# A change to a kernel

A Trainium2 kernel in raw Bass. Each change is traced through the code before it is run; then its result is given, and at the end why.

## The inputs

From the reference program:

~~~python
D_MODEL = 1024
BATCH = 1
SEQ = 256
DEPTH = 2
N_A_LAYERS = max(1, DEPTH // 2)
N_B_LAYERS = DEPTH - N_A_LAYERS
D_RNN = 1536
N_RNN_BLOCKS = 16
RNN_BLOCK = D_RNN // N_RNN_BLOCKS
CONV_WIDTH = 4
RGLRU_C = 8.0
D_FF = -(-8 * D_MODEL // (3 * 256)) * 256
N_HEADS = 16
N_KV_GROUPS = 4
HEADS_PER_GROUP = N_HEADS // N_KV_GROUPS
D_QK = 96
D_V = 64
ROPE_DIMS = D_QK // 4
ROPE_THETA = 500000.0
CMP_BLOCK = 32
CMP_STRIDE = 16
CMP_HIDDEN = 256
SEL_BLOCK = 64
SEL_TOPK = 8
WINDOW = 512
Q_BLOCK = 128
N_BRANCH = 3
EPS = 1e-6
N_MIXERS = 2
N_A = (DEPTH + 1) // N_MIXERS
N_B = DEPTH // N_MIXERS
S5_WIDTH = D_MODEL
S5_GROUP = 16
S5_GROUPS = S5_WIDTH // S5_GROUP
S5_STATE = 64
S5_CHUNK = 128
S5_DT_MIN = 1e-3
S5_DT_MAX = 1e-1
N_HEADS_2 = 8
HEAD_DIM = D_MODEL // N_HEADS_2
ATTN_WIDTH = N_HEADS_2 * HEAD_DIM
MOBA_BLOCK = 256
MOBA_TOPK = 3
ROT_DIM = HEAD_DIM // 4
D_FF_2 = 2816
MACARON_WEIGHT = 0.5
_drawn_inputs = setup_inputs
def setup_inputs(seed=0):
    out = dict(first_inputs(seed))
    for name, value in second_inputs(seed + 1).items():
        if name != "x":
            out[name + "_2"] = value
    return out
def setup_inputs(seed=0):
    import zlib
    import numpy as np
    out = dict(_drawn_inputs(seed))
    spreads = {}
    factors = {'norm_g': 3.683,
     'a_conv_b': 3.6,
     'a_b_ra': 8.0,
     'a_b_ix': 8.0,
     'kv_norm_g': 8.0,
     'cmp_pos_k': 8.0,
     'cmp_pos_v': 3.093,
     'b_gate_bias': 8.0,
     'ffn_norm_2': 3.506,
     'mix_norm_2': 5.904,
     's5_a_re_2': 8.0,
     's5_b_re_2': 2.892,
     's5_b_im_2': 2.913,
     's5_c_re_2': 2.963,
     's5_c_im_2': 2.906,
     'moba_q_norm_2': 8.0,
     'moba_k_norm_2': 8.0}
    for name, (base, spread) in spreads.items():
        noise = np.random.default_rng([zlib.crc32(name.encode()), seed]).standard_normal(out[name].shape)
        drawn = base * np.exp(spread * noise) if base else spread * noise
        out[name] = __import__('jax').numpy.asarray(drawn.astype(out[name].dtype))
    for name, factor in factors.items():
        out[name] = (out[name] * factor).astype(out[name].dtype)
    return out
~~~

## The kernel

This version passes the check below. Parts that the changes do not touch are left out, as marked.

~~~python
from contextlib import ExitStack
import numpy as np
import concourse.bass as bass
import concourse.mybir as mybir
ALU = mybir.AluOpType
ACT = mybir.ActivationFunctionType
AX = mybir.AxisListType
F32 = mybir.dt.float32
F32R = mybir.dt.float32r
I32 = mybir.dt.int32
P = 128
T = 256
D = 1024
KT = D // P
# ... lines 15 to 21 left out
GATES_AT = (7, 10, 13, 16)
DECAYS_AT = (8, 13, 15, 18)
RECUR_AT = (8, 13, 16, 18)
GELU_AT = {18: (0, 1), 19: (2,), 22: (3,), 23: (4, 5)}
FINISH_AT = (21, 22, 23)
# ... lines 27 to 32 stand in the diff
CS = 16
NC = (T - CB) // CS + 1
NA_CMASK = 3 * T + P
NA_TAB = NA_CMASK + 2 * NC
MO_TAB = 3 * T + P
# ... lines 38 to 72 left out
HALF = {"w8": 8 * P, "w22": 11 * P, "w12": 6 * P, "q96": 8 * 96, "gate": 8 * 24}
UNIT_MAX = 2 * HALF["w22"]
def layer_plan():
    return [
        dict(kind="rglru", gain="norm_00", scale=1.0),
        dict(kind="ffn", gain="norm_01", scale=1.0),
        dict(kind="nsa", gain="kv", scale=1.0),
        dict(kind="ffn", gain="norm_11", scale=1.0),
        dict(kind="ffn", gain="joint", scale=0.5),
        dict(kind="s5", gain="mix_0", scale=1.0),
        dict(kind="ffn", gain="ffn_01", scale=0.5),
        dict(kind="ffn", gain="ffn_10", scale=0.5),
        dict(kind="moba", gain="mix_1", scale=1.0),
        dict(kind="ffn", gain="ffn_11", scale=0.5),
    ]
UNITS = {
    "rglru": [("w8", 12), ("w12", 8)],
    "ffn": [("w8", 22), ("w22", 8)],
    "nsa": [("q96", 2), ("w8", 1), ("q96", 4), ("w8", 2), ("gate", 1), ("w8", 4), ("w8", 4), ("q96", 8), ("w8", 4)],
    "s5": [("w8", 12)],
    "moba": [("w8", 16)],
}
def number_phases(phases):
    units, at = [], {k: 0 for k in HALF}
    hg = extra = 0
    for n, ph in enumerate(phases):
# ... lines 99 to 112 left out
    for ph in phases:
# ... lines 114 to 116 left out
def two_blocks(nc, ins, out, phases):
    units = number_phases(phases)
    n_halves = 2 * len(units)
    with ExitStack() as ctx:
# ... lines 121 to 143 left out
        hg_hi = sb("hg_hi", [P, KT, T], F32R)
        hg_lo = sb("hg_lo", [P, KT, T], F32R)
# ... lines 146 to 155 left out
        rstd = sb("rstd", [P, T])
# ... lines 157 to 166 left out
        ffn = Region(*region)
        hid = ffn.sb("hid", [P, 2, FT * T], F32R)
        hid_hi, hid_lo = hid[:, 0], hid[:, 1]
        gate_s = ffn.sb("gate_s", [P, 2 * T])
# ... lines 171 to 174 left out
        bank = [nc.alloc_psum_tensor(f"bank{b}", [P, 512], F32) for b in range(8)]
# ... lines 176 to 179 left out
        half_used = sem("half_used")
# ... lines 181 to 185 left out
        h_half = sem("h_half")
        h_written = sem("h_written")
        hghi_made = sem("hghi_made")
        hg_made = sem("hg_made")
# ... lines 190 to 194 left out
        gate_scaled = sem("gate_scaled")
# ... lines 196 to 207 left out
        for ph in phases:
# ... lines 209 to 299 left out
        qk_f = [mo.sb(f"qk_f{i}", [P, 2, T]) for i in range(2)]
# ... lines 301 to 314 left out
        proj_read = sem("proj_read")
# ... lines 316 to 351 left out
        qkf_made = sem("qkf_made")
# ... lines 353 to 360 left out
        for ph in phases:
# ... lines 362 to 395 left out
        for ph in phases:
# ... lines 397 to 429 left out
        s5 = Region(region[0], after_ffn)
        u_s = s5.sb("u_s", [P, KT, T])
# ... lines 432 to 467 left out
        u_made = sem("u_made")
# ... lines 469 to 538 left out
        def _(pool):
# ... lines 540 to 550 left out
            def load_b(kt):
# ... lines 552 to 556 left out
                for part in range(2):
                    for row in range(LC):
                        powers = lp_dram[part, ST * row + 4 * kt:ST * row + 4 * kt + 4, :].rearrange("a n -> (a n)")
                        pool.dma_start(l_rows[32 * row:32 * row + 32, part, :], powers[None, :].broadcast_to([32, 4 * P])).then_inc(b_in, 16)
            def move_weights(ph, slot):
                f = ph["prep"]
                tiles = PREP_TILES[f]
                if slot == 0:
                    pool.wait_ge(half_used, 2 * ph["u0"])
# ... lines 566 to 589 left out
            def sum_squares(norm, ready, scaled=False, after=None):
                if norm >= 1:
                    pool.wait_ge(ms_made, norm)
# ... lines 593 to 633 left out
            def load_tables(ph):
                if ph["u0"]:
                    pool.wait_ge(half_used, 2 * ph["u0"])
# ... lines 637 to 670 left out
            def nsa_phase(ph):
# ... lines 672 to 681 left out
                pool.wait_ge(half_used, half0 + 18)
# ... lines 683 to 685 left out
                pool.wait_ge(half_used, half0 + 36)
# ... lines 687 to 701 left out
            def load_parameters(ph):
                pool.wait_ge(half_used, 2 * ph["u0"])
# ... lines 704 to 716 left out
            def s5_phase(ph):
# ... lines 718 to 725 left out
                pool.wait_ge(half_used, 2 * ph["u0"])
# ... lines 727 to 741 left out
            for ph in phases:
# ... lines 743 to 750 left out
                if ph["tables"]:
                    pool.wait_ge(ms_made, ph["norm"] + 1)
# ... lines 753 to 758 left out
                if not ph["last"]:
                    sum_squares(ph["norm"] + 1, lambda m: pool.wait_ge(h_written, h_count(ph["hw"], m)), ph["next"] == "joint",
                                (lambda m: move_weights(ph, PAIRS + m)) if ph["prep"] is not None else None)
        @block.scalar
        def _(act):
            for i in range(2):
                act.dma_start(h[:, 4 * i:4 * i + 4, :], ins["x"][:, 4 * i:4 * i + 4, :]).then_inc(x_in[i], 16)
            def split_hi(half, it=0):
# ... lines 767 to 774 left out
                if half >= SPLIT:
                    act.wait_ge(half_used, half - SPLIT + 1 + 2 * BODY * it)
                act.activation(w_hi[s][:, 0:n], raw[r][:, c * n:(c + 1) * n], ACT.Copy).then_inc(hi_made, 1)
            def make_hg_hi(gain_name, m):
                act.activation(hg_hi[:, m, :], h[:, m, :], ACT.Copy, scale=gain(gain_name, m)).then_inc(hghi_made, 1)
            def root(norm):
                act.wait_ge(ms_made, norm + 1)
# ... lines 782 to 788 left out
            def joint_root(norm):
                act.wait_ge(ms_made, norm + 1)
# ... lines 791 to 817 left out
            def ffn_phase(ph):
                half0 = 2 * ph["u0"]
                pairs0 = PAIRS * ph["f"]
                def pair(p, it=0):
# ... lines 822 to 826 left out
                    act.wait_ge(gate_scaled, pairs0 + p + 1 + 2 * it)
                    act.activation(silu_s[:, :], gate_s[:, :], ACT.Silu).then_inc(silu_made, 1)
# ... lines 829 to 945 left out
            def nsa_phase(ph):
# ... lines 947 to 952 left out
                def copy_queries(u):
                    act.wait_ge(proj_read, base + 11 + u + 1)
# ... lines 955 to 967 left out
                for j in range(50):
# ... lines 969 to 980 left out
                    if j == 35:
                        for side in range(2):
                            act.wait_ge(half_used, half0 + 28 + 8 * side)
                            act.activation(hid_t[:, side, :], bank[side][0:NG * NC, 0:T], ACT.Gelu_apprx_tanh).then_inc(cmp_gelu, 1)
# ... lines 985 to 1002 left out
            def moba_phase(ph):
                half0 = 2 * ph["u0"]
                att = Attention("moba")
                for j in range(22):
# ... lines 1007 to 1012 left out
                    if j < 16 and j % 2:
                        u = j // 2
                        act.wait_ge(qkf_made, u + 1)
                        if u >= 2:
                            act.wait_ge(qkms_made, u - 1)
                        act.activation(qk_sq[u % 2][:, :, :], qk_f[u % 2][:, :, :], ACT.Square).then_inc(qksq_made, 1)
# ... lines 1019 to 1034 left out
            def s5_table():
# ... lines 1036 to 1041 left out
                act.activation(decay[:, :, 1:CH], mag4[:, :, None].broadcast_to([P, ST, CH - 1]), ACT.Copy).then_inc(table_made, 1)
            def s5_phase(ph):
# ... lines 1044 to 1055 left out
                def hi_of_g(r):
                    if r == 0:
                        act.wait_ge(half_used, half0 + 8)
                    act.wait_ge(g_turned, r + 1)
                    g = u_s[:, 2 * r:2 * r + 2, :]
                    act.activation(g, two(y_bank(r)[:, :]), ACT.Copy).then_inc(g_kept, 1)
                    act.wait_ge(g_kept, r + 1)
                    act.activation(hg_hi[:, 2 * r:2 * r + 2, :], g, ACT.Copy).then_inc(ghi_made, 1)
                def two(x):
                    return x.rearrange("p (a t) -> p a t", a=2)
# ... lines 1066 to 1086 left out
                for mp in range(4):
                    if mp < 3:
                        split(12 + mp, 13 + mp)
                    act.wait_ge(half_used, half0 + 13 + mp)
# ... lines 1091 to 1095 left out
                    act.activation(out_hi[:, 2 * mp:2 * mp + 2, :], u_s[:, 2 * mp:2 * mp + 2, :], ACT.Copy).then_inc(outhi_made, 1)
# ... lines 1097 to 1122 left out
        def _(dve):
# ... lines 1124 to 1131 left out
            def make_hg_lo(gain_name, hg, m):
                dve.wait_ge(hghi_made, KT * hg + m + 1)
                dve.scalar_tensor_tensor(hg_lo[:, m, :], h[:, m, :], gain(gain_name, m),
                                         hg_hi[:, m, :].bitcast(F32), ALU.mult, ALU.subtract).then_inc(hg_made, 1)
            def invert(norm):
                dve.wait_ge(rms_made, norm + 1)
                dve.reciprocal(rstd[:, :], rms[:, :]).then_inc(rstd_made, 1)
                dve.wait_ge(rstd_made, norm + 1)
# ... lines 1140 to 1150 left out
            def twice(row):
                return row[:, None, :].broadcast_to([P, 2, T])
            def two(x):
                return x.rearrange("p (a t) -> p a t", a=2)
            def add_to_h(ph, m, psum):
                dve.scalar_tensor_tensor(h[:, m, :], psum[:, T:2 * T], ph["scale"], h[:, m, :], ALU.mult, ALU.add).then_inc(h_half, 1)
# ... lines 1157 to 1160 left out
            def project(ph, half0, per_tile):
                for m in range(KT):
# ... lines 1163 to 1165 left out
                    dve.wait_ge(half_used, half + per_tile)
# ... lines 1167 to 1193 left out
            def output_weights(kt):
# ... lines 1195 to 1202 left out
                c_re, c_im = (c_raw[:, part, None, :].broadcast_to([P, 2 * POW, P]).rearrange("p t (a n) -> p t a n", a=4) for part in range(2))
                first, second = (w.rearrange("p a t n -> p (a t) n")[:, :, tiles, None].broadcast_to([P, 2 * POW, 4, 32])
# ... lines 1205 to 1210 left out
            def input_weights(kt):
# ... lines 1212 to 1215 left out
                b_re = b_rows[:, 0:1, :].broadcast_to([P, 2, 4 * P])
# ... lines 1217 to 1226 left out
            def angles(r):
# ... lines 1228 to 1232 left out
                at = chunk_starts[:, None, :].broadcast_to(shape)
                whole, high, low = (x[:, tiles, None].broadcast_to(shape) for x in (s5_turn, s5_turn_hi, s5_turn_lo))
# ... lines 1235 to 1242 left out
            def ffn_phase(ph):
                half0 = 2 * ph["u0"]
                pairs0 = PAIRS * ph["f"]
                def pair(p, it=0):
                    half = half0 + 4 * p
                    gate, up = bank[2 * (p % 2)], bank[2 * (p % 2) + 1]
                    nth = pairs0 + p + 1 + 2 * it
                    split_lo(half + SPLIT, it)
                    if p == 0:
                        invert(ph["norm"])
# ... lines 1253 to 1259 stand in the diff
                    dve.tensor_tensor(two(up_s[:, :]), two(up[:, :]), twice(rstd), ALU.mult).then_inc(up_scaled, 1)
                    dve.wait_ge(silu_made, nth)
                    dve.wait_ge(up_scaled, nth)
                    dve.tensor_tensor(hid_f[:, :], up_s[:, :], silu_s[:, :], ALU.mult).then_inc(hidf_made, 1)
# ... lines 1264 to 1323 left out
            def rglru_phase(ph):
# ... lines 1325 to 1361 left out
                for j in range(2 * RT):
# ... lines 1363 to 1367 left out
                    if j < RT and j % 2:
# ... lines 1369 to 1373 left out
                        dve.wait_ge(half_used, half0 + j + 1)
                        dve.tensor_tensor(xb[:, m % (2 * GT):m % (2 * GT) + 2, 4:4 + T], two(bank[m // 2 % 4][:, :]), twice(rstd),
                                          ALU.mult).then_inc(xb_made, 1)
                    if j > RT and j % 2:
                        u = (j - RT) // 2
                        dve.wait_ge(half_used, half0 + j + 1)
# ... lines 1380 to 1404 left out
            def attention(att, at_step):
# ... lines 1406 to 1416 left out
                def factor(n):
# ... lines 1418 to 1428 left out
                    dve.tensor_tensor(p, p, fac_s[n % 2][:, :, None].broadcast_to([P, 4, keys]), ALU.mult).then_inc(prob_made, 1)
# ... lines 1430 to 1449 left out
            def nsa_phase(ph):
                half0 = 2 * ph["u0"]
                base = proj_n["nsa"]
                def blocks(dst, src, rows, col, groups, pos):
                    windows = src[rows].rearrange("p g (n j) -> p g n j", j=CS)
                    n_rows = rows.stop - rows.start
                    for part in range(2):
                        dve.tensor_tensor(
                            dst[rows, CS * part:CS * part + CS, col:col + groups * NC].rearrange("p j (g n) -> p j g n", g=groups),
                            windows[:, :, part:part + NC, :].rearrange("p g n j -> p j g n"),
                            pos[rows, CS * part:CS * part + CS][:, :, None, None].broadcast_to([n_rows, CS, groups, NC]), ALU.add)\
                           .then_inc(blk_made, 1)
                def lo_of_blocks(dst, src, hi, n):
                    dve.wait_ge(blkhi_made, n)
                    dve.tensor_tensor(dst[:, :, :], src[:, :, :], hi[:, :, :].bitcast(F32), ALU.subtract).then_inc(blklo_made, 1)
                targets = {0: kc_raw[0:96, 0:2, :], 1: kc_raw[0:96, 2:4, :], 2: vc_raw[:, :, :],
                           3: ks_s[0:96, 0:2, :], 4: ks_s[0:96, 2:4, :], 5: kw_s[0:96, 0:2, :], 6: kw_s[0:96, 2:4, :]}
                def keep_queries(u):
                    dve.wait_ge(half_used, half0 + 36 + 2 * u + 2)
                    dve.scalar_tensor_tensor(q_s[0:96, 2 * u:2 * u + 2, :], two(bank[NA_Q_BANKS[u]][0:96, :]), 96.0 ** -0.5,
                                             rstd[0:96, None, :].broadcast_to([96, 2, T]), ALU.mult, ALU.mult).then_inc(proj_read, 1)
                def masked_scores(part):
# ... lines 1472 to 1475 left out
                    for b in range(2):
                        for i in range(2):
                            dve.tensor_tensor(score_c[:, b, heads, 0:NC].rearrange("p (g e i) n -> p e g i n", g=2, e=2)[:, :, :, i, :],
                                              turned_c[:, P * (2 * b + i):P * (2 * b + i) + P].rearrange("p (e g n) -> p e g n", e=2, g=2)[:, :, :, 0:NC],
                                              na_tab[:, NA_CMASK + NC * b:NA_CMASK + NC * b + NC][:, None, None, :].broadcast_to([P, 2, 2, NC]),
                                              ALU.add).then_inc(sc_read, 1)
                def compressed_maxima(part):
# ... lines 1483 to 1487 left out
                    dve.tensor_tensor(x, x, top[:, :, :, None].broadcast_to([P, 2, 8, NC]), ALU.subtract).then_inc(sc_ready, 1)
                def compressed_probs(part):
# ... lines 1490 to 1498 left out
                    dve.tensor_tensor(x, x, den[:, :, :, None].broadcast_to([P, 2, 8, NC]), ALU.mult).then_inc(pc_made, 1)
                spills_done(dve, len(PREP_TILES[0]))
                own(dve.memset(kc_raw[:, :, :], 0.0))
                for j in range(50):
                    split_lo(half0 + j + SPLIT)
                    if j == 1:
                        invert(ph["norm"])
                        invert_by_token("nsa")
                    if 2 <= j < 10:
                        dve.wait_ge(hqhi_made, j - 1)
                        dve.scalar_tensor_tensor(hq_lo[:, j - 2, :], h[:, j - 2, :], gain("norm_10", j - 2),
                                                 hq_hi[:, j - 2, :].bitcast(F32), ALU.mult, ALU.subtract).then_inc(hq_made, 1)
                    if j < 14 and j % 2:
# ... lines 1512 to 1519 stand in the diff
                        dst = (v_sel, v_win)[u - 7]
                        for b in range(2):
                            dve.tensor_scalar(dst[:, b, :], bank[NA_V_BANKS[u - 7][b]][:, 0:T], rstd_tok[:, b:b + 1], None, ALU.mult)\
                               .then_inc(proj_read, 1)
                    if j == 7:
                        dve.wait_ge(tabs_in, 32)
                        dve.wait_ge(proj_read, base + 3)
# ... lines 1527 to 1536 left out
                    if j == 19:
                        dve.wait_ge(half_used, half0 + 20)
                        dve.tensor_tensor(gate_f[:, :], bank[4][0:48, 0:T], rstd[0:48, :], ALU.mult).then_inc(logits_scaled, 1)
# ... lines 1540 to 1544 left out
                    if j == 38:
# ... lines 1546 to 1549 left out
                        for m in range(2):
                            for e in range(2):
                                for a in range(2):
                                    at = 2 * NC * e + NC * a
                                    dve.tensor_copy(hv_rep[:, m, 2 * a + e, :].rearrange("p (i n) -> p i n", i=4)[:, :, 0:NC],
                                                    turned_t[:, 1, m, at:at + NC][:, None, :].broadcast_to([P, 4, NC]))\
                                       .then_inc(hid_kept, 1)
                    if j == 40:
# ... lines 1558 to 1563 left out
                        for i in range(4):
                            rows = slice(32 * i, 32 * i + 32)
                            dve.tensor_copy(vc_s[rows, :, i, :], bank[6][rows, 0:NG * 64].rearrange("p (g v) -> p g v", g=NG))\
# ... lines 1567 to 1578 left out
            def moba_phase(ph):
                half0 = 2 * ph["u0"]
                def keep_values(u):
                    dve.wait_ge(half_used, half0 + 18 + 2 * u)
                    for b in range(2):
                        dve.tensor_scalar(v_s[:, b, T * u:T * u + T], bank[MO_V_BANKS[u][b]][:, 0:T], rstd_tok[:, b:b + 1],
                                          None, ALU.mult).then_inc(proj_read, 1)
                for j in range(22):
                    split_lo(half0 + j + SPLIT)
                    if j == 1:
                        invert(ph["norm"])
                        invert_by_token("moba")
                    if j < 16 and j % 2:
                        u = j // 2
# ... lines 1593 to 1599 stand in the diff
                        dve.tensor_scalar(qk_rstd[:, :, 0:8], qk_rstd[:, :, 0:8], float(P) ** -0.5, None, ALU.mult).then_inc(qkrstd_made, 1)
                    if j >= 16 and j % 2:
                        keep_values((j - 16) // 2)
                    if j == 19:
                        dve.wait_ge(tabs_in, 16 * (2 * ("nsa" in sub_n) + 1))
                        for u in range(4):
                            dve.wait_ge(krs_made, u + 1)
                            dve.wait_ge(turned, turn_n["moba"] + 4 + u + 1)
                            k = qk_s[:, 8 + 2 * u:10 + 2 * u, :]
                            dve.tensor_tensor(k, k, two(bank[MO_KR_BANKS[u]][:, :]), ALU.mult).then_inc(k_scaled, 1)
# ... lines 1610 to 1612 left out
                attention(Attention("moba"), {1: lambda: keep_values(3), 3: last_weights})
# ... lines 1614 to 1685 left out
                         dve.tensor_scalar(pc_second[:, 1], p, -1.0, None, ALU.mult)])
            def s5_phase(ph):
                half0 = 2 * ph["u0"]
                def split(a, b):
                    for j in range(a, b):
# ... lines 1691 to 1697 stand in the diff
                    t = [x[:, :, :] for x in rot]
                    z_re, z_im = (b[:, :].rearrange("p (a c) -> p a c", a=8) for b in z_banks(r))
                    h_re, h_im = h_s[r % 2][:, 0], h_s[r % 2][:, 1]
                    def flat(x):
                        return x.rearrange("p a c -> p (a c)")
# ... lines 1703 to 1724 left out
                def lo_of_g(r):
                    dve.wait_ge(ghi_made, r + 1)
                    dve.tensor_tensor(hg_lo[:, 2 * r:2 * r + 2, :], u_s[:, 2 * r:2 * r + 2, :], hg_hi[:, 2 * r:2 * r + 2, :].bitcast(F32),
                                      ALU.subtract).then_inc(glo_made, 1)
                split(0, 2)
                invert(ph["norm"])
# ... lines 1731 to 1747 left out
                for mp in range(4):
                    dve.wait_ge(glu_sig, 2 * mp + 2)
                    uu = u_s[:, 2 * mp:2 * mp + 2, :]
# ... lines 1751 to 1766 left out
            for ph in phases:
                if ph["kind"] == "ffn":
# ... lines 1769 to 1773 left out
                elif ph["kind"] == "moba":
                    moba_phase(ph)
                elif ph["kind"] == "s5":
                    s5_phase(ph)
        @block.tensor
        def _(pe):
            def three_passes(psum, w_hi_ap, w_lo_ap, x_hi_ap, x_lo_ap, first, last, **kw):
                pe.matmul(psum, w_hi_ap, x_hi_ap, start=first, stop=False, **kw)
                pe.matmul(psum, w_hi_ap, x_lo_ap, start=False, stop=False, **kw)
                return pe.matmul(psum, w_lo_ap, x_hi_ap, start=False, stop=last, **kw)
            def wide_passes(psum, w_hi_ap, w_lo_ap, x_pair, first, last):
                pe.matmul(psum[:, :].rearrange("p (a t) -> p a t", a=2), w_hi_ap, x_pair, start=first, stop=False)
                return pe.matmul(psum[:, 0:T], w_lo_ap, x_pair[:, 0, :], start=False, stop=last)
            def weights(half, it=0):
                pe.wait_ge(lo_made, half + 1 + 2 * BODY * it)
                return w_hi[half % SPLIT], w_lo[half % SPLIT]
            def mean_square(norm):
                pe.wait_ge(sumsq_made, norm)
# ... lines 1792 to 1799 left out
            def joint_mean_squares(norm):
                pe.wait_ge(sumg_made, KT - 1)
                pe.matmul(bank[NORM_BANK][:, T:2 * T], ones_d[:, :], sumsq_g[:, :], start=True, stop=True)
                mean_square(norm)
            def from_hg(half, psum, it=0, hg=None, cols=P):
                hi, lo = weights(half, it)
                for k in range(KT):
                    if hg is not None:
                        pe.wait_ge(hg_made, KT * hg + k + 1)
# ... lines 1809 to 1814 stand in the diff
                        pe.wait_ge(h_written, h_count(ph["hw"], m - 2))
                    k = 0
                    for j in range(halves):
                        hi, lo = weights(half0 + m * halves + j)
                        for q in range(per_half):
                            if m == 0:
                                ready(k)
                            last = wide_passes(bank[2 + m % 2], hi[:, q * P:(q + 1) * P], lo[:, q * P:(q + 1) * P],
                                               x[:, :, k, :], k == 0, k == halves * per_half - 1)
                            k += 1
                        last.then_inc(half_used, 1)
            def ffn_phase(ph):
                half0 = 2 * ph["u0"]
                pairs0 = PAIRS * ph["f"]
                def pair(p, it=0):
                    half = half0 + 4 * p
                    for side in range(2):
                        psum = bank[2 * (p % 2) + side]
# ... lines 1833 to 1841 stand in the diff
                    for p in range(PAIRS):
                        pair(p)
                        s5_products(ph, p)
                else:
                    pair(0)
# ... lines 1847 to 1850 left out
                def down(m, it=0):
                    if m >= 2:
                        pe.wait_ge(h_written, h_count(ph["hw"], m - 2) + 2 * it)
                    for j in range(2):
                        half = half1 + 2 * m + j
                        pe.wait_ge(lo_made, half + 1 + 4 * it)
                        hi, lo = w_hi[half % SPLIT], w_lo[half % SPLIT]
                        for q in range(FT // 2):
# ... lines 1859 to 1861 left out
                            last = wide_passes(bank[2 + m % 2], hi[:, q * P:(q + 1) * P], lo[:, q * P:(q + 1) * P],
                                               hid[:, :, k * T:(k + 1) * T], k == 0, k == FT - 1)
                        last.then_inc(half_used, 1)
# ... lines 1865 to 1893 left out
            def rglru_phase(ph):
                half0 = 2 * ph["u0"]
                def gates(g):
# ... lines 1897 to 1902 left out
                    for side in range(2):
                        for m in range(GT):
                            n = side * GT + m
                            psum = bank[5 + n // 2][:, n % 2 * T:(n % 2 + 1) * T]
                            tiles = [(i, k) for i, (k, mm) in enumerate(BD_TILES) if mm == m]
                            for i, k in tiles:
                                last = pe.matmul(psum, gate_w[:, (side * 4 + g) * 7 + i, :], xc[:, slot + k, :],
# ... lines 1910 to 1926 left out
            def mean_square_by_token(norm):
                pe.wait_ge(sumsq_made, norm)
                pe.matmul(bank[NORM_BANK][:, 0:T], ones_d[:, :], sumsq[:, :], start=True, stop=True)
                for b in range(2):
                    last = pe.matmul(bank[NORM_BANK][:, T + b:T + b + 1], sumsq[:, P * b:P * b + P], ones_d[:, 0:1], start=True, stop=True)
                last.then_inc(ms_made, 1)
            def token_major(half, side, psum):
                hi, lo = weights(half)
                for b in range(2):
                    t = slice(P * b, P * b + P)
                    for q in range(KT // 2):
                        k = side * (KT // 2) + q
                        w = slice(q * T, (q + 1) * T)
                        out_ap = psum[b][:, 0:T]
                        pe.matmul(out_ap, hg_hi[:, k, t], hi[:, w], start=k == 0, stop=False)
                        pe.matmul(out_ap, hg_lo[:, k, t], hi[:, w], start=False, stop=False)
                        last = pe.matmul(out_ap, hg_hi[:, k, t], lo[:, w], start=False, stop=k == KT - 1)
                last.then_inc(half_used, 1)
            def attention(att, score, pv, step_waits, after_scores, at_step):
                def scores(n):
# ... lines 1947 to 1952 left out
                    for a, x in enumerate(banks):
                        pe.matmul(x, att.mask_ident, att.mask[:, T - keys:T][:, None, :].broadcast_to([P, per, keys]), start=True, stop=False)
# ... lines 1955 to 1967 left out
                def outputs(job):
# ... lines 1969 to 1972 left out
                    psum = bank[(7, 4)[job % 2]]
                    for i in range(4):
                        last = pv(psum, group, b, i)
# ... lines 1976 to 1989 left out
                        outputs(job - 1)
                    turn(n)
                outputs(att.jobs - 1)
                kept0[0] = kept_at(att, att.steps)
            kept0 = [0]
# ... lines 1995 to 2012 stand in the diff
                    for q in range(KT // 2):
                        k = c * (KT // 2) + q
                        last = three_passes(bank[4][0:48, 0:T], hi[:, 48 * q:48 * q + 48], lo[:, 48 * q:48 * q + 48],
                                            hq_hi[:, k, :], hq_lo[:, k, :], k == 0, k == KT - 1)
                    last.then_inc(half_used, 1)
                for j in range(20, 28):
                    hi, lo = weights(half0 + j)
                    if j == 20:
                        pe.wait_ge(proj_read, base + 11)
                        pe.wait_ge(tabs_in, 32)
                        pe.wait_ge(blklo_made, 1)
                    for q in range(4):
                        tok = 4 * (j - 20) + q
                        w = slice(T * q, T * q + T)
                        last = three_passes(bank[0][0:NG * NC, 0:T], blk_k_hi[0:96, tok, :], blk_k_lo[0:96, tok, :], hi[0:96, w], lo[0:96, w],
                                            tok == 0, tok == CB - 1)
                    last.then_inc(half_used, 1)
# ... lines 2030 to 2034 left out
                for j in range(28, 36):
                    hi, lo = weights(half0 + j)
                    if j == 28:
                        pe.wait_ge(blklo_made, 2)
                    for q in range(4):
                        tok = 4 * (j - 28) + q
                        w = slice(T * q, T * q + T)
                        last = three_passes(bank[1][0:NG * NC, 0:T], blk_v_hi[:, tok, :], blk_v_lo[:, tok, :], hi[:, w], lo[:, w],
                                            tok == 0, tok == CB - 1)
                    last.then_inc(half_used, 1)
                def compressed_rows(part):
                    pe.wait_ge(cmp_kept, 5)
                    pe.wait_ge(proj_read, base + 15 + 4 * part)
# ... lines 2048 to 2070 left out
                def query_half(j):
# ... lines 2072 to 2074 left out
                    if j % 2 == 0 and u >= 4:
                        pe.wait_ge(proj_read, base + 11 + NA_Q_FREED[u] + 1)
                    hi, lo = weights(half0 + j)
                    for k in range(KT):
                        last = three_passes(bank[NA_Q_BANKS[u]][0:96, j % 2 * T:(j % 2 + 1) * T], hi[:, 96 * k:96 * k + 96], lo[:, 96 * k:96 * k + 96],
                                            hq_hi[:, k, :], hq_lo[:, k, :], k == 0, k == KT - 1)
                    last.then_inc(half_used, 1)
                for j in range(36, 50):
# ... lines 2083 to 2087 left out
                    if j == 38:
                        pe.wait_ge(cmp_gelu, 2)
                        for side in range(2):
                            for m in range(2):
                                at = 64 * (2 * side + m)
                                last = pe.transpose(bank[5][:, at:at + NG * NC], hid_t[:, side, P * m:P * m + P],
# ... lines 2094 to 2109 left out
                def pv(psum, group, b, i):
                    out_ap = psum[64 * (i % 2):64 * (i % 2) + 64, P * (i // 2):P * (i // 2) + P]
# ... lines 2112 to 2117 left out
                def step_waits(n):
                    group = att.step(n)[2]
                    pe.wait_ge(turned, turn_n["nsa"] + 4 + 2 * group + 2)
                    if n < 4:
                        pe.wait_ge(mask_kept, 1)
                        pe.wait_ge(proj_read, base + 16 + n)
# ... lines 2124 to 2136 left out
            def moba_phase(ph):
                half0 = 2 * ph["u0"]
                def mean_of_heads(u):
                    pe.wait_ge(qksq_made, u + 1)
                    for c in range(2):
                        for b in range(2):
# ... lines 2143 to 2155 stand in the diff
                def values(u):
                    if u >= 2:
                        pe.wait_ge(proj_read, proj_n["moba"] + 2 * u)
                    for c in range(2):
                        token_major(half0 + 16 + 2 * u + c, c, [bank[i] for i in MO_V_BANKS[u]])
                        if u == c == 0:
                            mean_of_heads(7)
                def key_scales():
                    pe.wait_ge(tabs_in, 16 * (2 * ("nsa" in sub_n) + 1))
                    pe.wait_ge(qkrstd_made, 1)
                    pe.wait_ge(tok_rms_made, tok_n["moba"] + 1)
                    for u in range(4):
                        for c in range(2):
                            for b in range(2):
                                r = qk_rstd[:, b, 8 + 2 * u + c:9 + 2 * u + c].broadcast_to([P, P])
                                last = pe.matmul(bank[MO_KR_BANKS[u]][:, T * c + P * b:T * c + P * b + P], r, att.ident, start=True, stop=True)
                        last.then_inc(krs_made, 1)
                pe.wait_ge(qkf_made, 6)
                values(0)
                values(1)
                pe.wait_ge(qkf_made, 8)
# ... lines 2177 to 2180 left out
                def pv(psum, group, b, i):
                    hd = 4 * group + i
                    job = 2 * group + b
                    for kt in range(b + 1):
                        last = pe.matmul(psum[:, P * i:P * i + P], v_s[:, kt, P * hd:P * hd + P], att.prob_t[job % 2][:, kt, i, :],
# ... lines 2186 to 2192 left out
                def all_values():
                    pe.wait_ge(proj_read, proj_n["moba"] + 8)
                attention(att, score, pv, step_waits, lambda: values(3), {0: all_keys, 1: all_values})
                project(ph, half0 + 24, 1, 8, mo_o,
                        lambda k: pe.wait_ge(o_made, job_n["moba"] + 2 * (k // 4) + 2))
            def s5_phase(ph):
# ... lines 2199 to 2213 left out
                def turn_inputs(r):
                    pe.wait_ge(u_made, r + 1)
# ... lines 2216 to 2218 left out
                    for q in range(4):
                        for step in range(LC):
                            row = LC - 1 - step
                            last = pe.matmul(out[32 * row:32 * row + 32, :, q, :], rows_of(q),
                                             by_chunk(u_s[:, 2 * r:2 * r + 2, :])[:, :, :, step], start=True, stop=True)
# ... lines 2224 to 2248 left out
                def gate_products(i, columns):
                    side, mp = divmod(i, 4)
                    hi, lo = weights(half0 + 8 + i)
                    for mm in columns:
                        m = 2 * mp + mm
                        if side == 0 and mm == columns[0]:
# ... lines 2255 to 2258 left out
                        for kk in range(4):
                            k = 4 * side + kk
                            if mp == 0 and mm == 0 and kk % 2 == 0:
                                pe.wait_ge(glo_made, k // 2 + 1)
                            w = slice((2 * kk + mm) * P, (2 * kk + mm + 1) * P)
                            last = three_passes(bank[GLU_BANKS[m]][:, 0:T], hi[:, w], lo[:, w], hg_hi[:, k, :], hg_lo[:, k, :],
                                                k == 0, k == KT - 1)
                    if columns[-1] == 1:
                        last.then_inc(half_used, 1)
# ... lines 2268 to 2276 stand in the diff
                turn_inputs(0)
                u_half(2, 0)
                chunk_inputs(0)
                turn_inputs(1)
                u_half(2, 1)
                chunk_inputs(1)
                u_half(3, 0)
                turn_inputs(2)
                u_half(3, 1)
# ... lines 2286 to 2306 left out
            for ph in phases:
                if ph["kind"] == "ffn":
# ... lines 2309 to 2313 left out
                elif ph["kind"] == "moba":
                    moba_phase(ph)
                elif ph["kind"] == "s5":
# ... lines 2317 to 2323 left out
def units_cols(w, cols):
    n = w.shape[1]
    return w.reshape(KT, P, n // (2 * cols), 2, cols).transpose(2, 1, 3, 0, 4).reshape(n // (2 * cols), P, 2 * KT * cols)
# ... lines 2327 to 2329 left out
def units_moving(w, cols):
    n = w.shape[1]
    return w.reshape(2, KT // 2, P, n // cols, cols).transpose(3, 2, 0, 1, 4).reshape(n // cols, P, KT * cols)
def gate_up(gate, up):
    return np.stack([units_8(gate), units_8(up)], axis=1).reshape(-1, P, 2 * KT * P)
# ... lines 2335 to 2365 left out
def rows_padded(a, rows=P):
# ... lines 2367 to 2373 left out
def lay_out(i):
# ... lines 2375 to 2433 left out
    def by_row(re, im):
        rows = np.stack([block_pairs(a).reshape(KT, 4, P, 32).transpose(3, 0, 1, 2).reshape(32, KT, 4 * P) for a in (re, im)], axis=2)
# ... lines 2436 to 2451 left out
~~~

## The check

Each version is built for the chip and then run in the instruction-level simulator with its race detector on. The run must end, and the outputs must be finite and agree with the reference within bounds. A version can fail by a data race, a semaphore race, a deadlock, NaN or inf, wrong values, a read of memory that it has not written, or a refusal by the build. The simulator fills memory that was never written with NaN and refuses most reads of bytes that still belong to an earlier tile.

## Change 1, to the kernel above

~~~diff
--- before.py
+++ after.py
@@ -27,6 +27,7 @@
 RAW = 4
 SPLIT = 4
 BODY = 4
+FIRST_BANK = {"ffn": 5, "nsa": 5, "moba": 6, "s5": 3}
 NH = 16
 NG = 4
 CB = 32
@@ -1253,7 +1254,11 @@
                         if ph["joint"]:
                             close_block()
                     dve.wait_ge(half_used, half + 2 + 2 * BODY * it)
-                    dve.tensor_tensor(two(gate_s[:, :]), two(gate[:, :]), twice(rstd), ALU.mult).then_inc(gate_scaled, 1)
+                    if p == 0:
+                        dve.tensor_tensor(gate_s[:, 0:T], gate[:, 0:T], rstd[:, :], ALU.mult)
+                        dve.tensor_tensor(gate_s[:, T:2 * T], bank[FIRST_BANK["ffn"]][:, T:2 * T], rstd[:, :], ALU.mult).then_inc(gate_scaled, 1)
+                    else:
+                        dve.tensor_tensor(two(gate_s[:, :]), two(gate[:, :]), twice(rstd), ALU.mult).then_inc(gate_scaled, 1)
                     split_lo(half + SPLIT + 1, it)
                     split_lo(half + SPLIT + 2, it)
                     dve.wait_ge(half_used, half + 4 + 2 * BODY * it)
@@ -1512,8 +1517,12 @@
                         u = j // 2
                         rows = P if u == 2 else 96
                         dve.wait_ge(half_used, half0 + j + 1)
-                        dve.tensor_tensor(targets[u], two(bank[u % 4][0:rows, :]), rstd[0:rows, None, :].broadcast_to([rows, 2, T]),
-                                          ALU.mult).then_inc(proj_read, 1)
+                        if u == 0:
+                            dve.tensor_tensor(targets[0][:, 0, :], bank[0][0:96, 0:T], rstd[0:96, :], ALU.mult)
+                            dve.tensor_tensor(targets[0][:, 1, :], bank[FIRST_BANK["nsa"]][0:96, T:2 * T], rstd[0:96, :], ALU.mult).then_inc(proj_read, 1)
+                        else:
+                            dve.tensor_tensor(targets[u], two(bank[u % 4][0:rows, :]), rstd[0:rows, None, :].broadcast_to([rows, 2, T]),
+                                              ALU.mult).then_inc(proj_read, 1)
                     if j in (15, 17):
                         u = j // 2
                         dve.wait_ge(half_used, half0 + j + 1)
@@ -1593,7 +1602,11 @@
                         dve.wait_ge(half_used, half0 + j + 1)
                         if u >= 2:
                             dve.wait_ge(q_copied, turn_q["moba"] + u - 1)
-                        dve.tensor_tensor(qk_f[u % 2][:, :, :], two(bank[u % 4][:, :]), twice(rstd), ALU.mult).then_inc(qkf_made, 1)
+                        if u == 0:
+                            dve.tensor_tensor(qk_f[0][:, 0, :], bank[0][:, 0:T], rstd[:, :], ALU.mult)
+                            dve.tensor_tensor(qk_f[0][:, 1, :], bank[FIRST_BANK["moba"]][:, T:2 * T], rstd[:, :], ALU.mult).then_inc(qkf_made, 1)
+                        else:
+                            dve.tensor_tensor(qk_f[u % 2][:, :, :], two(bank[u % 4][:, :]), twice(rstd), ALU.mult).then_inc(qkf_made, 1)
                     if j == 17:
                         dve.wait_ge(qkrms_made, 1)
                         own(dve.reciprocal(qk_rstd[:, :, :], qk_rms[:, :, :]))
@@ -1691,7 +1704,11 @@
                         split_lo(half0 + j + SPLIT)
                 def keep_u(r):
                     dve.wait_ge(half_used, half0 + 2 * r + 2)
-                    dve.tensor_tensor(u_s[:, 2 * r:2 * r + 2, :], two(bank[5 + r % 2][:, :]), twice(rstd), ALU.mult).then_inc(u_made, 1)
+                    if r == 0:
+                        dve.tensor_tensor(u_s[:, 0, :], bank[5][:, 0:T], rstd[:, :], ALU.mult)
+                        dve.tensor_tensor(u_s[:, 1, :], bank[FIRST_BANK["s5"]][:, T:2 * T], rstd[:, :], ALU.mult).then_inc(u_made, 1)
+                    else:
+                        dve.tensor_tensor(u_s[:, 2 * r:2 * r + 2, :], two(bank[5 + r % 2][:, :]), twice(rstd), ALU.mult).then_inc(u_made, 1)
                 def states(r):
                     tiles = slice(8 * r, 8 * r + 8)
                     cos, sin, keep = cos_t[:, tiles, :], sin_t[:, tiles, :], decay[:, tiles, :]
@@ -1809,6 +1826,20 @@
                     last = three_passes(psum, hi[:, k * cols:(k + 1) * cols], lo[:, k * cols:(k + 1) * cols],
                                         hg_hi[:, k, :], hg_lo[:, k, :], k == 0, k == KT - 1)
                 last.then_inc(half_used, 1)
+            def two_from_hg(half, psums, hg, cols=P):
+                sides = [(weights(half + c), psums[c]) for c in range(2)]
+                def tile(c, k):
+                    (hi, lo), psum = sides[c]
+                    return three_passes(psum, hi[:, k * cols:(k + 1) * cols], lo[:, k * cols:(k + 1) * cols],
+                                        hg_hi[:, k, :], hg_lo[:, k, :], k == 0, k == KT - 1)
+                for c in range(2):
+                    for k in range(KT - 1):
+                        if c == 0:
+                            pe.wait_ge(hg_made, KT * hg + k + 1)
+                        tile(c, k)
+                pe.wait_ge(hg_made, KT * hg + KT)
+                for c in range(2):
+                    tile(c, KT - 1).then_inc(half_used, 1)
             def project(ph, half0, halves, per_half, x, ready):
                 for m in range(KT):
                     if m >= 2:
@@ -1833,9 +1864,11 @@
                         if p:
                             done = pairs0 + p - 1 + 2 * it
                             pe.wait_ge(up_scaled if side else gate_scaled, done)
-                        for c in range(2):
-                            from_hg(half + 2 * side + c, psum[:, c * T:(c + 1) * T], it,
-                                    hg=ph["hg"] if p == 0 and side == 0 and c == 0 else None)
+                        if p == 0 and side == 0:
+                            two_from_hg(half, [psum[:, 0:T], bank[FIRST_BANK["ffn"]][:, T:2 * T]], ph["hg"])
+                        else:
+                            for c in range(2):
+                                from_hg(half + 2 * side + c, psum[:, c * T:(c + 1) * T], it)
                         if p == 0 and side == 0:
                             (joint_mean_squares if ph["joint"] else mean_square)(ph["norm"])
                 if ph["prep"] is not None:
@@ -1995,18 +2028,18 @@
             def nsa_phase(ph):
                 half0 = 2 * ph["u0"]
                 base = proj_n["nsa"]
-                for j in range(18):
+                two_from_hg(half0, [bank[0][0:96, 0:T], bank[FIRST_BANK["nsa"]][0:96, T:2 * T]], ph["hg"], 96)
+                mean_square_by_token(ph["norm"])
+                for j in range(2, 18):
                     u = j // 2
                     if j % 2 == 0 and u >= 4:
                         pe.wait_ge(proj_read, base + u - 3)
                     if j in (4, 5):
                         from_hg(half0 + j, bank[u % 4][:, j % 2 * T:(j % 2 + 1) * T])
                     elif j < 14:
-                        from_hg(half0 + j, bank[u % 4][0:96, j % 2 * T:(j % 2 + 1) * T], hg=ph["hg"] if j == 0 else None, cols=96)
+                        from_hg(half0 + j, bank[u % 4][0:96, j % 2 * T:(j % 2 + 1) * T], cols=96)
                     else:
                         token_major(half0 + j, j % 2, [bank[i] for i in NA_V_BANKS[u - 7]])
-                    if j == 1:
-                        mean_square_by_token(ph["norm"])
                 pe.wait_ge(hq_made, KT)
                 for c in range(2):
                     hi, lo = weights(half0 + 18 + c)
@@ -2143,13 +2176,13 @@
                             n = 16 * b + 2 * u + c
                             last = pe.matmul(bank[5][:, n:n + 1], qk_sq[u % 2][:, c, P * b:P * b + P], ones_d[:, 0:1], start=True, stop=True)
                     last.then_inc(qkms_made, 1)
-                for j in range(16):
+                two_from_hg(half0, [bank[0][:, 0:T], bank[FIRST_BANK["moba"]][:, T:2 * T]], ph["hg"])
+                mean_square_by_token(ph["norm"])
+                for j in range(2, 16):
                     u = j // 2
                     if j % 2 == 0 and u >= 4:
                         pe.wait_ge(qkf_made, u - 3)
-                    from_hg(half0 + j, bank[u % 4][:, j % 2 * T:(j % 2 + 1) * T], hg=ph["hg"] if j == 0 else None)
-                    if j == 1:
-                        mean_square_by_token(ph["norm"])
+                    from_hg(half0 + j, bank[u % 4][:, j % 2 * T:(j % 2 + 1) * T])
                     if j % 2 and u >= 1:
                         mean_of_heads(u - 1)
                 att = Attention("moba")
@@ -2268,9 +2301,8 @@
                 def u_half(u, c):
                     if c == 0 and u >= 2:
                         pe.wait_ge(u_made, u - 1)
-                    from_hg(half0 + 2 * u + c, bank[5 + u % 2][:, c * T:(c + 1) * T], hg=ph["hg"] if u == 0 and c == 0 else None)
-                u_half(0, 0)
-                u_half(0, 1)
+                    from_hg(half0 + 2 * u + c, bank[5 + u % 2][:, c * T:(c + 1) * T])
+                two_from_hg(half0, [bank[5][:, 0:T], bank[FIRST_BANK["s5"]][:, T:2 * T]], ph["hg"])
                 mean_square(ph["norm"])
                 u_half(1, 0)
                 u_half(1, 1)
~~~

### Trace

1. Hunks in order.
 - `FIRST_BANK` is new: ffn 5, nsa 5, moba 6, s5 3.
 - DVE ffn `pair`: for p == 0 the gate is read as `gate[:, 0:T]` (bank 0) plus bank 5 columns T:2T; `gate_scaled` is incremented on the second read.
 - DVE nsa u == 0: bank 0 and bank 5, rows 0:96; `proj_read` on the second.
 - DVE moba u == 0: bank 0 and bank 6; `qkf_made` on the second.
 - DVE s5 `keep_u(0)`: bank 5 columns 0:T and bank 3 columns T:2T; `u_made` on the second.
 - PE: new `two_from_hg`, which waits on `lo_made` and `hg_made` and increments `half_used` twice.
 - PE call sites in ffn, nsa, moba and s5 replace the first two `from_hg` calls; the nsa and moba loops start at 2.

2. Counts. The old pair of halves incremented `half_used` once each; `tile(c, KT - 1).then_inc(half_used, 1)` does so for c = 0 and 1. The total after the pair is half0 + 2 in all four phases. The mean square still follows the pair. For s5 r = 0, `dve.wait_ge(half_used, half0 + 2 * r + 2)` needs half0 + 2, so both groups are complete when DVE reads.

3. Can the weights deadlock? `weights(half)` and `weights(half + 1)` are both awaited before any matmul, so `lo_made` must reach half + 2. With SPLIT = 4, halves half and half + 1 use different slots. Their slots were last used by half - 4 and half - 3, released by the previous phase's matmuls, which precede on PE. ACT waits `half - SPLIT + 1`, so nothing here depends on the new matmuls. DVE's unconditional `split_lo` placement at the preceding phase's end is partly left out; the ffn code calls `split_lo(half + SPLIT, it)` before `invert` and nsa calls `split_lo(half0 + j + SPLIT)`, so the first four lo halves belong to the earlier phase. No cycle is seen.

4. Accumulation flags. Groups c = 0 and c = 1 are open together: c = 0 runs k = 0..6, then c = 1 runs k = 0..6, then both finish k = 7. The Trainium skill's PSUM page says a first matmul clears the bits of the whole bank on the quadrants it writes, so these two open groups in one bank would break. Here they lie in banks 0 and 5, 0 and 5, 0 and 6, 5 and 3. All pairs differ, so the k = 7 tiles add properly.

5. Two DVE reads with one increment: is the first covered? DVE is a FIFO and the first write's consumer waits on the second's semaphore. In s5, `turn_inputs(0)` waits `u_made` 1, and the two outputs are disjoint halves. The PSUM inputs are single per instruction and `rstd` is in SBUF; the shapes are [P, T] or [96, T]. Legal. For bank release, moba's and nsa's u = 4 write to bank 0 waits on the same counters as before.

6. When may the new c = 1 banks be written? In `two_from_hg` the c = 1 loop of k = 0..6 carries no wait of its own; the strongest wait before it is `hg_made` at KT*hg + 7. `pe.wait_ge(hg_made, KT * hg + KT)` comes only after all 14 tiles. So when c = 1 starts, h tile 7 need not have been added.

7. What still reads PSUM then? The phase before s5 is an ffn. Its `down(m)` writes `bank[2 + m % 2]`: m = 6 in bank 2, m = 7 in bank 3. DVE's `add_to_h` reads `psum[:, T:2 * T]` of that bank, and its left-out second part evidently reads the other half, ending in `h_written`. PE reuse of bank 3 inside `down` is guarded by `h_written` for m - 2, but m = 7 has no successor in that phase.

8. s5: c = 1, k = 0 writes `bank[3][:, T:2T]` with start=True, exactly the columns `add_to_h` for m = 7 reads. The guard is `hg_made` number 7, from `make_hg_lo` of m = 6, whose data come from h tile 6 in bank 2. Only number 8 derives from h tile 7. The old code put these columns in bank 5, and `from_hg` for c = 0 waited for all eight first. By data dependence nothing orders PE's write after DVE's read of bank 3.

9. Could DVE's own order close it? If `make_hg_lo(6)` stood behind the bank 3 adds in DVE's FIFO, number 7 might imply the read had at least started. The lines placing it are left out. The split of k = 7 from the rest is useful precisely when tile 6 is ready before tile 7, which leans against that order.

10. The other phases. Banks 5, 5 and 6 are not 2 or 3, so the pending m = 7 add does not touch them. Earlier users of them (such as rglru gates in 5 to 7, nsa and moba attention, and s5's `u_half`) were read before the preceding projection could take its inputs. moba's `mean_of_heads` uses bank 5, not 6. In ffn with prep, `s5_products(ph, 0)` follows `pair(0)`; its banks are left out, so a clash with DVE's read of bank 5 cannot be judged. `NORM_BANK` is left out too; rglru's use of 0..3 and 5..7 suggests 4.

11. Weighing: the sure-looking fault is s5's second half in bank 3, written after only seven `hg_made` steps while the ffn's last tile, also in bank 3, may still be read by DVE. That is an unordered write against a read in one bank, and the race detector should report it. If the detector did not, overwritten sums would give wrong values. The doubt is the unseen DVE order of step 9. Forecast: a data race.

Verdict before the run: it fails with a data race (chance of passing: 21 in 100).

### Result

The version failed with a data race.

~~~text
PsumBankConflict: PSUM bank conflict (core 0): PE WRITE(bank3) and the earlier DVE READ(bank3) both use PSUM bank 3, partitions 0-31, and nothing orders them: the earlier instruction is DVE instruction #1072 and engine PE is only synchronized with DVE instructions through #1070.
Prior Instruction I-6238 : DVE TensorScalarPtr wait:S[half_used]>=280 out=[dt.float32@h_49_set+1792:[[2048, 128], [1, 256]]] in=[dt.float32@bank3_set+256:[[512, 128], [1, 256]], 0.5, dt.float32@h_49_set+1792:[[2048, 128], [1, 256]]] op0=AluOpType.mult reverse0=False op1=AluOpType.add reverse1=False apply_transpose=False is_tensor_scalar_addr=False is_scalar_tensor_tensor=True is_tensor_tensor_scan=False negate_second_output=False  update:S[h_half]++1
Current Instruction I-13694 :  PE Matmult out=[dt.float32@bank3_set+256:[[512, 128], [1, 256]]] in=[dt.float32r@hg_hi_50_set:[[2048, 128], [1, 256]], dt.float32r@w_hi1_58_set:[[1408, 128], [1, 128]]] start_tensor_calc=True stop_tensor_calc=False tile_size=(128, 128) tile_position=(0, 0) 
~~~

## Trying a fix

Step 8 found it: the matmul into `bank3_set+256` is the c = 1 half of s5, and DVE #1072 is `add_to_h` for m = 7, beyond the #1070 known to PE. The half needs a bank whose reads precede `hg_made` number 7; bank 0 is one.

~~~diff
--- before.py
+++ after.py
@@ -28,5 +28,5 @@
 SPLIT = 4
 BODY = 4
-FIRST_BANK = {"ffn": 5, "nsa": 5, "moba": 6, "s5": 3}
+FIRST_BANK = {"ffn": 5, "nsa": 5, "moba": 6, "s5": 0}
 NH = 16
 NG = 4
~~~

The ffn's last reader of bank 0 is a gate read on DVE, well before the `make_hg_lo` behind `hg_made` number 7. Writer and reader both take the bank from `FIRST_BANK`. After the pair, PE writes only `NORM_BANK`, likely 4, and bank 6 until `turn_inputs(0)` waits for `u_made`, so the sums survive. Counts are unchanged. The remaining risk is a hidden clash in a later phase, where banks 5 and 6 rest on left-out lines; a pass is likely. Chance of passing: 88 in 100.

The patched version passed the check.

The pass confirms that entry "s5" was the fault and that banks 5, 5 and 6 hold for the other phases in the simulator; the patched version was not run on a chip. It cures the fault and gives up nothing of the change: the early c = 1 tiles remain. Another cure is to await all eight `hg_made` steps before c = 1 in s5, at the cost of that overlap. `NORM_BANK` as 4 was a guess at a left-out line, and that a gate read is the ffn's last use of bank 0 also rests on left-out lines, among them the banks of `s5_products`.

## Why change 1 failed

The rule is the skill's PSUM page: two engines on one bank and the same 32-partition quadrant need an order between them, whichever reads or writes. Before the change the c = 0 half waited for all eight `hg_made` steps before the c = 1 half began.

On a chip that page gives a collision error and wrong reads when the accesses overlap, and the first matmul overwrites columns still to be added: harm depending on timing (not run).

The trace in hindsight. The forecast was right, and steps 6 to 8 decided it.

The result settles step 9's doubt: DVE's own order does not cover the read. The pass of the patched version settles step 10's doubts over banks 5, 5 and 6 and the unseen `s5_products` for this checker, as those entries are unchanged there.

Step 3 on `split_lo` placement, step 7's "evidently reads the other half" and step 10's "suggests 4" rested on left-out lines or a guess.

To carry over. When matmuls are moved ahead of a semaphore wait or to another bank, list what the waits had also ordered: for each output bank, find the last earlier accesses by other engines to that bank and its quadrants, and check that a wait already passed covers those very accesses.
